# A change to a kernel

A Trainium2 kernel in raw Bass. Each change is traced through the code before it is run; then its result is given, and at the end why.

## The inputs

From the reference program:

~~~python
D_MODEL = 1024
BATCH = 1
SEQ = 512
DEPTH = 1
D_MIX = D_MODEL
D_RG = D_MIX // 2
D_SC = D_MIX - D_RG
RG_HEADS = 8
RG_HEAD_DIM = D_RG // RG_HEADS
RG_CONV = 4
RG_C = 8.0
SC_GROUPS = 8
SC_CONV = 3
D_IN_PROJ = 2 * D_RG + 3 * D_SC
N_GROUPS = 4
EXPERTS_PER_GROUP = 8
N_EXPERTS = N_GROUPS * EXPERTS_PER_GROUP
TOP_K = 2
D_EXPERT = D_MODEL // 4
LN_EPS = 1e-5
DEEPNORM_ALPHA = (2 * DEPTH) ** 0.25
DEEPNORM_BETA = (8 * DEPTH) ** -0.25
kernel_name = "hymba_rglru_shortconv_hmoe_deepnorm"
_drawn_inputs = setup_inputs
def setup_inputs(seed: int = 0) -> dict:
    key = jax.random.key(seed)
    ks = jax.random.split(key, 24)
    f32 = jnp.float32
    nrm = lambda k, shape, scale: jax.random.normal(k, shape, f32) * scale
    x = jax.random.normal(ks[0], (BATCH, SEQ, D_MODEL), f32)
    w_in = nrm(ks[1], (D_MODEL, D_IN_PROJ), D_MODEL ** -0.5)
    rg_conv_w = nrm(ks[2], (RG_CONV, D_RG), RG_CONV ** -0.5)
    rg_conv_b = nrm(ks[3], (D_RG,), 0.02)
    rg_gate_a_w = nrm(ks[4], (RG_HEADS, RG_HEAD_DIM, RG_HEAD_DIM), RG_HEAD_DIM ** -0.5)
    rg_gate_a_b = nrm(ks[5], (D_RG,), 0.02)
    rg_gate_x_w = nrm(ks[6], (RG_HEADS, RG_HEAD_DIM, RG_HEAD_DIM), RG_HEAD_DIM ** -0.5)
    rg_gate_x_b = nrm(ks[7], (D_RG,), 0.02)
    u = jax.random.uniform(ks[8], (D_RG,), f32, 0.9, 0.999)
    sq = u ** (1.0 / RG_C)
    rg_lambda = jnp.log(sq) - jnp.log1p(-sq)
    sc_conv_w = nrm(ks[9], (SC_CONV, D_SC), SC_CONV ** -0.5)
    w_out = nrm(ks[10], (D_MIX, D_MODEL), D_MIX ** -0.5) * DEEPNORM_BETA
    ln1_g = 1.0 + nrm(ks[11], (D_MODEL,), 0.02)
    ln1_b = nrm(ks[12], (D_MODEL,), 0.02)
    router_group_w = nrm(ks[13], (D_MODEL, N_GROUPS), D_MODEL ** -0.5)
    router_group_b = nrm(ks[14], (N_GROUPS,), 0.01)
    router_expert_w = nrm(ks[15], (D_MODEL, N_EXPERTS), D_MODEL ** -0.5)
    router_expert_b = nrm(ks[16], (N_EXPERTS,), 0.01)
    exp_w_gate = nrm(ks[17], (N_EXPERTS, D_MODEL, D_EXPERT), D_MODEL ** -0.5)
    exp_w_up = nrm(ks[18], (N_EXPERTS, D_MODEL, D_EXPERT), D_MODEL ** -0.5)
    exp_w_down = nrm(ks[19], (N_EXPERTS, D_EXPERT, D_MODEL), D_EXPERT ** -0.5) * DEEPNORM_BETA
    ln2_g = 1.0 + nrm(ks[20], (D_MODEL,), 0.02)
    ln2_b = nrm(ks[21], (D_MODEL,), 0.02)
    return {"x": x, "w_in": w_in, "rg_conv_w": rg_conv_w, "rg_conv_b": rg_conv_b,
            "rg_gate_a_w": rg_gate_a_w, "rg_gate_a_b": rg_gate_a_b,
            "rg_gate_x_w": rg_gate_x_w, "rg_gate_x_b": rg_gate_x_b,
            "rg_lambda": rg_lambda, "sc_conv_w": sc_conv_w, "w_out": w_out,
            "ln1_g": ln1_g, "ln1_b": ln1_b,
            "router_group_w": router_group_w, "router_group_b": router_group_b,
            "router_expert_w": router_expert_w, "router_expert_b": router_expert_b,
            "exp_w_gate": exp_w_gate, "exp_w_up": exp_w_up, "exp_w_down": exp_w_down,
            "ln2_g": ln2_g, "ln2_b": ln2_b}
def setup_inputs(seed=0):
    import zlib
    import numpy as np
    out = dict(_drawn_inputs(seed))
    spreads = {}
    factors = {'rg_gate_a_b': 36.758,
     'rg_gate_x_b': 35.302,
     'router_group_b': 18.269,
     'router_expert_b': 8.0,
     'ln2_g': 8.72,
     'ln2_b': 8.116}
    for name, (base, spread) in spreads.items():
        noise = np.random.default_rng([zlib.crc32(name.encode()), seed]).standard_normal(out[name].shape)
        drawn = base * np.exp(spread * noise) if base else spread * noise
        out[name] = __import__('jax').numpy.asarray(drawn.astype(out[name].dtype))
    for name, factor in factors.items():
        out[name] = (out[name] * factor).astype(out[name].dtype)
    return out
~~~

## The kernel

This version passes the check below. Parts that the changes do not touch are left out, as marked.

~~~python
from contextlib import ExitStack
import concourse.bass as bass
from concourse import mybir
F32 = mybir.dt.float32
F32R = mybir.dt.float32r
BF16 = mybir.dt.bfloat16
F16 = mybir.dt.float16
U32 = mybir.dt.uint32
I32 = mybir.dt.int32
ALU = mybir.AluOpType
ACT = mybir.ActivationFunctionType
AX = mybir.AxisListType.X
P = 128
BLOCK = 64
LAID = 6
RING = LAID + 2
ROWS = 2
TOP_K = 2
RG_C = 8.0
LN_EPS = 1e-5
ALPHA = 2.0 ** 0.25
# ... lines 22 to 28 left out
PIECES = 4
# ... lines 30 to 33 left out
):
    _, T, D = x.shape
# ... lines 36 to 38 left out
    N_EXP, _, F = exp_w_gate.shape
    PER_GROUP = N_EXP // N_GROUPS
    NR = N_GROUPS + N_EXP
    TT = T // P
    KT = D // P
    CT = D_RG // P
    H = D // 2
    CHUNK = 2048
# ... lines 47 to 52 left out
    MAX_OVER = TOP_K * T // BLOCK
    ITEMS = N_EXP + MAX_OVER
    assert T == 512 and D == 1024 and D_RG == D_SC == 512 and F == 256 and N_OUT == 4
    PARAMS = RG_TAPS + 4 + SC_TAPS
    P_RGW, P_RGB, P_AB, P_XB, P_LAM, P_SCW = 0, RG_TAPS, RG_TAPS + 1, RG_TAPS + 2, RG_TAPS + 3, RG_TAPS + 4
    with ExitStack() as ctx:
        base = -(-nc.sbuf_base // 64) * 64
        place = [base]
        def at(name, shape, dt, offset):
            return nc.alloc_sbuf_tensor_at(name, shape, dt, offset=offset)
        def sb(name, shape, dt=F32):
# ... lines 64 to 66 left out
            t = at(name, shape, dt, place[0])
            place[0] += -(-n // 32) * 32
            return t
        ident = sb("ident", [P, P])
# ... lines 71 to 76 left out
        wr_place = place[0]
# ... lines 78 to 80 left out
        moments = sb("moments", [P, TT, 2])
        rstd = sb("rstd", [P, TT])
        shift = sb("shift", [P, TT])
# ... lines 84 to 90 left out
        chosen_e = sb("chosen_e", [P, TOP_K, TT])
        chosen_b = sb("chosen_b", [P, TT, N_EXP], BF16)
        rank = sb("rank", [P, TOP_K * TT])
        expert = sb("expert", [P, TOP_K * TT])
# ... lines 95 to 98 left out
        obase = sb("obase", [P, TOP_K * TT])
        blk = sb("blk", [P, TOP_K * TT])
        item = sb("item", [P, TOP_K * TT])
        slot = sb("slot", [P, TOP_K * TT])
# ... lines 103 to 114 left out
        vexp = sb("vexp", [P, TT])
        wsum = sb("wsum", [P, TT])
        weight = sb("weight", [P, TOP_K, TT])
        iota_f = sb("iota_f", [P, 140])
        down4, up_slot_e = iota_f[:, 0:N_GROUPS], iota_f[:, 4:4 + N_EXP]
        up_slot = iota_f[:, 36:36 + BLOCK]
        x_place = iota_f[:, 100:100 + TOP_K * TT]
        y_place = iota_f[:, 108:108 + TOP_K * TT]
        half_no_row = iota_f[:, 116:117]
        up_block = iota_f[:, 120:120 + 1 + MAX_OVER]
        first_place = place[0]
        xres = sb("xres", [P, TT, D])
        ln_g = sb("ln_g", [P, D])
        ln_b = sb("ln_b", [P, D])
        wgu_first = at("wgu_first", [P, 2, KT, F], F32, first_place)
        wdn_first = at("wdn_first", [P, 2, D], F32, first_place + 16384)
        shared = place[0]
        xTg = [sb(f"xTg{b}", [P, 4, P]) for b in range(2)]
        gated = [sb(f"gated{b}", [BLOCK, F]) for b in range(2)]
        hid = [sb(f"hid{b}", [P, F]) for b in range(2)]
        hidT = [sb(f"hidT{b}", [P, 2, BLOCK]) for b in range(2)]
        ys = [sb(f"ys{b}", [P, H]) for b in range(ROWS)]
        xg = [sb(f"xg{b}", [P, H]) for b in (1, 0)][::-1]
        scaled = sb("scaled", [P, D])
# ... lines 139 to 144 stand in the diff
        wdn = [at(f"wdn{s}", [P, 2, D], F32, ring + s * SLOT + 16384) for s in range(LAID)]
        spare = ring + LAID * SLOT
        wgu.append(at("wgu_spare", [P, 2, KT, F], F32, spare))
        wgu.append(wgu_first)
        wdn.append(wdn_first)
        wdn.append(at("wdn_extra", [P, 2, D], F32, spare + 16384))
        assert spare + 24576 <= nc.sbuf_usable_end, (spare, nc.sbuf_usable_end)
        raw = [at(f"raw{b}", [P, CHUNK], F32, spare + 8192 * b) for b in range(2)]
        xT_hi = at("xT_hi", [P, KT, T], F32R, ring)
        xT_lo = at("xT_lo", [P, KT, T], F32R, ring + 16384)
        chan = ring + 32768
        PAD = RG_TAPS - 1
        rg_pad = [at(f"rg_pad{j}", [P, PAD + T], F32, chan + 2080 * j) for j in range(CT)]
        assert 2080 * CT <= 8320
        chan += 8320
        sc_c = [at(f"sc_c{j}", [P, T], F32, chan - 8320 + 2080 * j) for j in range(CT)]
        conv = [at(f"conv{j}", [P, T], F32, chan + 2080 * j) for j in range(CT)]
        sc_pad = [at(f"sc_pad{j}", [P, SC_TAPS - 1 + T], F32, chan + 2080 * j) for j in range(CT)]
        chan += 8320
        gr = [at(f"gr{j}", [P, T], F32, chan + 2048 * j) for j in range(CT)]
        sc_conv = [at(f"sc_conv{j}", [P, T], F32, chan + 2048 * j) for j in range(CT)]
        chan += 8192
        gi = [at(f"gi{j}", [P, T], F32, chan + 2048 * j) for j in range(CT)]
        y_sc = [at(f"y_sc{j}", [P, T], F32, chan + 2048 * j) for j in range(CT)]
# ... lines 169 to 171 left out
        assert chan <= ring + 3 * SLOT
# ... lines 173 to 178 left out
        y_rest = at("y_rest", [P, 2 * KT * P], F32R, shared_y)
        y_base = ring + 5 * SLOT + 16384
        def y_cols(lo, k, skip):
            c = skip + (lo * KT + k) * P
            return slice(c, c + P)
# ... lines 184 to 190 left out
        iota_i = at("iota_i", [P, 140], I32, y_base + 4096)
        tanh3 = at("tanh3", [P, T], F32, y_base + 2048)
        wg = at("wg", [P, CT, 2, 64], F32, shared_y + 4096)
        bias_across = at("bias_across", [P, CT, PARAMS], F32, shared_y + 6144)
        th = [tanhs[:, j, :] for j in range(3)] + [tanh3[:, :]]
        h1 = at("h1", [P, TT, D], F32, ring + SLOT)
        ln2g = at("ln2g", [P, D], F32, ring + SLOT + 16384)
        ln2b = at("ln2b", [P, D], F32, ring + SLOT + 20480)
        pair_y = [[at(f"pair_y{k}_{t}", [P, D], F32, ring + 2 * SLOT + 4096 * (TOP_K * t + k)) for k in range(TOP_K)] for t in range(TT)]
        diag = at("diag", [P, 1 + TOP_K * TT, P], F32, ring + 3 * SLOT + 8192)
        NP = TOP_K * TT
        route = shared + 9216
        chosen = at("chosen", [P, TOP_K, TT, N_EXP], F32, route)
        prod = at("prod", [P, TOP_K, TT, N_EXP], F32, route + 1024)
        masked = at("masked", [P, TT, N_EXP], F32, route + 2048)
        hot_slot = at("hot_slot", [P, NP, BLOCK], F16, shared + 4096)
        hot_x = at("hot_x", [P, NP, N_EXP], F16, shared + 5120)
        hot_y = at("hot_y", [P, NP, N_EXP], F16, shared + 5632)
        over_match = at("over_match", [P, NP, MAX_OVER], F32, route + 2048)
        over_x_hot = at("over_x_hot", [P, NP, MAX_OVER], F16, route + 2560)
        over_y_hot = at("over_y_hot", [P, NP, MAX_OVER], F16, route + 2816)
        hot_first = at("hot_first", [P, TT, BLOCK], F32, route + 2048)
        over_slot = at("over_slot", [P, NP, BLOCK], F16, wr_place)
        over_cmp = at("over_cmp", [1, MAX_OVER, N_EXP], F16, route + 3072)
# ... lines 215 to 221 stand in the diff
        def sem(name):
            return ctx.enter_context(nc.semaphore(name))
        params_in = sem("params_in")
        gates_in = sem("gates_in")
        x_in = [sem(f"x_in{q}") for q in range(PIECES)]
        raw_in = [sem(f"raw_in{b}") for b in range(2)]
        raw_first = [sem(f"raw_first{q}") for q in range(PIECES)]
        ln1_in = sem("ln1_in")
        ln2_in = sem("ln2_in")
        router_in = sem("router_in")
        gu_in = [sem(f"gu_in{s}") for s in range(RING)]
        dn_in = [sem(f"dn_in{s}") for s in range(RING)]
        over_gu_in = sem("over_gu_in")
        over_dn_in = sem("over_dn_in")
        ident_done = sem("ident_done")
        const_pool = sem("const_pool")
        const_done = sem("const_done")
        pads_zero = sem("pads_zero")
        par_turned = sem("par_turned")
        par_ready = sem("par_ready")
        x_turned = sem("x_turned")
        xT_hi_ready = sem("xT_hi_ready")
        xT_lo_ready = sem("xT_lo_ready")
# ... lines 245 to 288 left out
        weights_ready = sem("weights_ready")
# ... lines 290 to 299 left out
        gu_summed = sem("gu_summed")
# ... lines 301 to 307 left out
        pairs_in = [[sem(f"pairs_in{t}_{k}") for k in range(TOP_K)] for t in range(TT)]
        h1_in = sem("h1_in")
        diag_ready = sem("diag_ready")
# ... lines 311 to 313 left out
        moments2_ready = sem("moments2_ready")
        normed2 = sem("normed2")
        out_ready = sem("out_ready")
        out_ready_pool = sem("out_ready_pool")
        out_scaled = sem("out_scaled")
# ... lines 319 to 336 left out
        def static(i):
            return isinstance(i, int)
# ... lines 339 to 344 left out
        def gu_of(w, e):
            w = w[e:e + 1] if static(e) else w[bass.ds(e, 1)]
            return w.rearrange("a (p k) f -> p (a k f)", p=P)
        def dn_of(e):
            w = exp_w_down[e:e + 1] if static(e) else exp_w_down[bass.ds(e, 1)]
# ... lines 350 to 352 left out
        def slot_of(q):
            return q % RING
        def loads_of(q, r):
            return r + q // RING + 1
        def rounds(engine, body):
            head, turns = RING + 1, (N_EXP - 1 - (RING + 1)) // RING
            for q in range(head):
                body(q, 0)
            with engine.Fori(0, turns) as r:
                for u in range(RING):
                    body(head + u, r)
            for q in range(head + turns * RING, N_EXP):
# ... lines 365 to 370 left out
        def before(q, r):
            n = RING // ROWS
            return r * (16 * n) + 16 * (q // ROWS) if not static(r) else 16 * (r * n + q // ROWS)
# ... lines 374 to 377 left out
        def wait_free(eng, done, i, lag):
            if not static(i) or i >= lag:
# ... lines 380 to 382 left out
        def _(sp_):
            def load_x(q):
                cols = slice(q * D // PIECES, (q + 1) * D // PIECES)
                sp_.dma_start(xres[:, :, cols], x_rows_dram[:, cols].rearrange("(t p) d -> p t d", p=P)).then_inc(x_in[q], 16)
            def load_first(q):
                ks = slice(q * KT // PIECES, (q + 1) * KT // PIECES)
# ... lines 389 to 429 left out
            def used_by(q, r):
                return q + r * RING - RING
            def refill_gu(q, r):
                sp_.wait_ge(gu_summed, used_by(q, r) + 1)
                load_gu(q + r * RING, slot_of(q), gu_in[slot_of(q)])
            def refill_dn(q, r):
                sp_.wait_ge(dn_summed, used_by(q, r) + 1)
                load_dn(q + r * RING, slot_of(q), dn_in[slot_of(q)])
            head, turns = RING, (N_EXP - 1 - RING) // RING
            refill_gu(head, 0)
            with sp_.Fori(0, turns) as r:
                for u in range(RING):
                    refill_gu(head + u + 1, r)
                    refill_dn(head + u, r)
            for q in range(head + turns * RING, N_EXP):
# ... lines 445 to 448 left out
            sp_.wait_ge(gu_summed, last_of_1 + 1)
# ... lines 450 to 458 left out
            sp_.dma_start(ln2g[:, :], row(ln2_g).to_broadcast([P, D])).then_inc(ln2_in, 16)
            sp_.dma_start(ln2b[:, :], row(ln2_b).to_broadcast([P, D])).then_inc(ln2_in, 16)
# ... lines 461 to 464 left out
            for t in range(TT):
                for k in range(TOP_K):
                    src = y_pairs[2 * (k * T + t * P):2 * (k * T + (t + 1) * P), :]
                    sp_.dma_start(pair_y[t][k][:, :], src.rearrange("(p a) h -> p (a h)", a=2)).then_inc(pairs_in[t][k], 16)
            for t in range(TT - 1):
                sp_.wait_ge(out_ready_pool, t + 1)
                sp_.wait_ge(out_ready, t + 1)
                sp_.dma_start(out_rows[t * P:(t + 1) * P, :], pair_y[t][1][:, :]).then_inc(out_stored, 16)
            for h in range(2):
                sp_.wait_ge(out_ready, TT + h)
                cols = slice(h * H, (h + 1) * H)
                sp_.dma_start(out_rows[(TT - 1) * P:, cols], pair_y[TT - 1][1][:, cols]).then_inc(out_stored, 16)
            sp_.wait_ge(out_stored, 16 * (TT + 1))
        @block.gpsimd
        def _(pool):
            pool.memset(ident[:, :], 0.0).then_inc(ident_done, 1)
            pool.wait_ge(ident_done, 1)
            pool.affine_select(out=ident[:, :], in_=ident[:, :], compare_op=ALU.not_equal, fill=1.0,
# ... lines 483 to 489 left out
            for k in range(TOP_K):
                pool.iota(iota_i[:, 100 + TT * k:100 + TT * (k + 1)], pattern=[[2 * P, TT]], base=-int(NO_ROW), channel_multiplier=2).then_inc(const_pool, 1)
            pool.iota(iota_i[:, 108:116], pattern=[[2 * P, TOP_K * TT]], base=-int(NO_ROW), channel_multiplier=2).then_inc(const_pool, 1)
# ... lines 493 to 537 left out
            def scatter(b, rows):
                pool.indirect_dma_start(out=y_pairs, out_offset=bass.IndirectOffsetOnAxis(ap=rows, axis=0),
                                        in_=ys[b][:, :], in_offset=None,
                                        bounds_check=2 * TOP_K * T - 1, oob_is_err=False).then_inc(y_scattered[b], 16)
# ... lines 542 to 547 left out
                    gather(i % ROWS, x_rows[:, i + ROWS:i + ROWS + 1])
                done = i - SCATTER_LAG
                if done == 0:
                    pool.wait_ge(rows_ready, 2)
                if done >= 0:
                    pool.wait_ge(y_copied, done + 1)
                    scatter(done % ROWS, y_rows[:, done:done + 1])
            def over_rows(j):
                i, n = j + N_EXP, j * 5
                pool.wait_ge(rows_ready, 4)
                pool.wait_ge(pool_chain, n + 1)
                pool.tensor_tensor(held[:, :], held[:, :], held[:, :], ALU.mult).then_inc(pool_chain, 1)
                pool.tensor_copy(x_row_now[:, :], x_rows[:, bass.ds(i, 1)]).then_inc(pool_chain, 1)
                pool.tensor_copy(y_row_now[:, :], y_rows[:, bass.ds(i, 1)]).then_inc(pool_chain, 1)
                pool.wait_ge(pool_chain, n + 4)
                pool.wait_ge(xg_turned, i)
                pool.tensor_tensor(held[:, :], held[:, :], held[:, :], ALU.mult).then_inc(pool_chain, 1)
                gather(0, x_row_now[:, :])
                pool.wait_ge(pool_chain, n + 5)
                pool.wait_ge(y_copied, i + 1)
                pool.tensor_tensor(held[:, :], held[:, :], held[:, :], ALU.mult).then_inc(pool_chain, 1)
                scatter(0, y_row_now[:, :])
                pool.wait_ge(y_scattered[0], 16 * j + 16 + mains(0))
                pool.wait_ge(pool_chain, n + 6)
            overflow(pool, over_rows)
            pool.wait_ge(ln2_in, 32)
            for t in range(TT - 1):
                z = pair_y[t][1][:, 0:H]
                pool.wait_ge(normed2, t + 1)
                pool.tensor_tensor(z, z, ln2g[:, 0:H], ALU.mult).then_inc(out_scaled, 1)
                pool.wait_ge(out_scaled, t + 1)
                pool.tensor_tensor(z, z, ln2b[:, 0:H], ALU.add).then_inc(out_ready_pool, 1)
        @block.scalar
        def _(act):
            for n, v in enumerate((rg_conv_w, row(rg_conv_b), row(rg_gate_a_b), row(rg_gate_x_b), row(rg_lambda), sc_conv_w)):
                at_row = (P_RGW, P_RGB, P_AB, P_XB, P_LAM, P_SCW)[n]
                act.dma_start(par_rows[at_row:at_row + v.shape[0], :], v).then_inc(params_in, 16)
            def first_cols(t, q):
                return t[:, q * CHUNK // PIECES:(q + 1) * CHUNK // PIECES]
            def split_hi_first(q):
                act.wait_ge(raw_first[q], 16)
                act.activation(first_cols(w_hi[0], q), first_cols(raw[0], q), ACT.Copy).then_inc(w_hi_first if q < PIECES - 1 else w_hi_ready, 1)
            def split_hi(c):
                act.wait_ge(raw_in[c % 2], 16 * (c // 2 + c % 2))
                if c == N_CHUNKS - 1:
                    act.wait_ge(w_lo_ready, c)
                elif c >= HL:
                    chunks_used(act, c - HL + 1)
                act.activation(w_hi[c][:, :], raw[c % 2][:, :], ACT.Copy).then_inc(w_hi_ready, 1)
            for k in range(KT):
                if k % (KT // PIECES) == 0:
                    split_hi_first(k * PIECES // KT)
                act.wait_ge(x_turned, k + 1)
                act.activation(xT_hi[:, k, :], psum[k][:, :], ACT.Copy).then_inc(xT_hi_ready, 1)
            def evacuate(c, func, dst):
                for n in range(2):
                    act.wait_ge(projected, 2 * c + n + 1)
                    act.activation(dst[2 * (c % 2) + n], psum[(2 * c + n) % 4][:, :], func).then_inc(act_evacuated, 1)
            def y_split_hi(k, src):
                act.wait_ge(y_ready, k + 1)
                dst, parts = y_tiles(0, k), by_tiles(src)
                act.activation(dst[0], parts[0], ACT.Copy)
                act.activation(dst[1], parts[1], ACT.Copy).then_inc(y_hi_ready, 1)
# ... lines 611 to 614 left out
            act.activation(sp[:, 1, :], sp[:, 0, :], ACT.Exp, scale=-1.0).then_inc(lam_exp, 1)
            pad_dst = [t[:, PAD:PAD + T] for t in rg_pad]
            for s in range(N_CHUNKS - 2):
                split_hi(s + 2)
                if s in (1, 2):
                    evacuate(s - 1, ACT.Copy, pad_dst)
                if s in (3, 4):
                    evacuate(s - 1, ACT.Gelu_apprx_tanh, [gelu_g[:, j, :] for j in range(CT)])
                if s in (4, 5):
                    if s == 5:
                        act.wait_ge(xc_ready, CT)
                        evacuate(s - 1, ACT.Copy, [t[:, :] for t in sc_c])
                    for j in range(2 * s - 8, 2 * s - 6):
                        act.wait_ge(gates_summed, j + 1)
                        for which, dst, at_bias in ((0, gr[j], P_AB), (1, gi[j], P_XB)):
                            src = slice(64 * which, 64 * which + 64)
                            for q in range(2):
                                bias = (par if q == which else bias_across)[src, j, at_bias:at_bias + 1]
                                act.activation(dst[64 * q:64 * q + 64, :], psum[4 + 2 * (j % 2) + q][src, :], ACT.Sigmoid, bias=bias).then_inc(gates_ready, 1)
# ... lines 634 to 637 left out
                if s == 6:
                    evacuate(s - 1, ACT.Copy, [t[:, :] for t in sc_c])
                if s == 5:
                    act.wait_ge(c8_ready, 1)
                    for j in range(CT):
                        act.wait_ge(gates_ready, 4 * j + 2)
                        act.activation(th[j], gr[j][:, :], ACT.Tanh, scale=nc8[:, j:j + 1]).then_inc(act_chain, 1)
                        act.wait_ge(act_chain, j + 1)
                        act.activation(gr[j][:, :], gr[j][:, :], ACT.Exp, scale=c8[:, j:j + 1]).then_inc(decay_in, 1)
# ... lines 647 to 652 left out
            def copy_h1T(t):
                for n in range(2):
                    act.wait_ge(h1_turned, 2 * t + n + 1)
                    if t >= 2:
                        act.wait_ge(logits_summed, t - 1)
                    act.activation(h1T[t % 2][:, 4 * n:4 * n + 4, :], psum[4 + 2 * (t % 2) + n][:, :], ACT.Copy).then_inc(h1T_ready, 1)
            for t in range(TT):
                act.wait_ge(var_ready, t + 1)
                act.activation(rstd[:, t:t + 1], rstd[:, t:t + 1], ACT.Sqrt).then_inc(dev_ready, 1)
                if t >= 1:
                    copy_h1T(t - 1)
            copy_h1T(TT - 1)
            act.wait_ge(gdiff_ready, 2)
            act.activation(gexp[:, :, :], gexp[:, :, :], ACT.Exp).then_inc(gexp_ready, 1)
            act.activation(vexp[:, :], vdiff[:, :], ACT.Exp).then_inc(gexp_ready, 1)
            def gate(i, b, lag):
                act.wait_ge(gu_summed, i + 1)
                wait_free(act, hid_ready, i, lag)
                act.activation(gated[b][:, :], psum[2 + b][0:BLOCK, 0:F], ACT.Silu).then_inc(gated_ready, 1)
            def copy_y(i, b, yb, scattered):
                act.wait_ge(dn_summed, i + 1)
                if not static(scattered) or scattered > 0:
                    act.wait_ge(y_scattered[yb], scattered)
# ... lines 676 to 682 stand in the diff
                if q >= 1:
                    copy_main_y(q - 1, r)
            rounds(act, act_item)
            copy_main_y(N_EXP - 1, 0)
            def act_over(j):
# ... lines 688 to 698 stand in the diff
                if t < TT - 1:
                    act.wait_ge(moments2_ready, t + 1)
                    act.activation(pair_y[t][1][:, 0:H], z_of(t, 0), ACT.Identity,
                                   bias=shift[:, t:t + 1], scale=rstd[:, t:t + 1]).then_inc(normed2, 1)
        @block.tensor
        def _(pe):
            def keep_busy(bank, n):
                for _ in range(n):
                    pe.transpose(bank[:, 0:P], ident[:, :], ident[:, :])
            pe.wait_ge(ident_done, 2)
            keep_busy(psum[7], WARM_UP_START)
            def turn_x_columns(q):
                pe.wait_ge(x_in[q], 16)
                for k in range(q * KT // PIECES, (q + 1) * KT // PIECES):
                    for t in range(TT):
                        mm = pe.transpose(psum[k][:, t * P:(t + 1) * P], xres[:, t, k * P:(k + 1) * P], ident[:, :])
                    mm.then_inc(x_turned, 1)
            turn_x_columns(0)
            def products(dst, a_hi, a_lo, b_hi, b_lo, start, stop):
                pe.matmul(dst, a_hi, b_hi, start=start, stop=False)
                pe.matmul(dst, a_hi, b_lo, start=False, stop=False)
                return pe.matmul(dst, a_lo, b_hi, start=False, stop=stop)
            for c in range(N_IN):
                hi, lo = (w[c][:, :].rearrange("p (k n) -> p k n", k=KT) for w in (w_hi, w_lo))
                if c == 0:
                    for q in range(PIECES):
                        if q < PIECES - 1:
                            pe.wait_ge(w_hi_first, q + 1)
                            pe.wait_ge(w_lo_first, q + 1)
# ... lines 728 to 756 left out
                if c == 0:
                    pe.wait_ge(params_in, 16 * 6)
                    for j in range(CT):
                        pe.transpose(psum[7][:, j * PARAMS:(j + 1) * PARAMS], par_rows[:, j * P:(j + 1) * P], ident[0:PARAMS, 0:PARAMS])
                    for j in range(CT):
                        for q in range(2):
                            other = j * P + 64 * (1 - q)
                            mm = pe.matmul(psum[7][64 * q:64 * q + 64, (CT + j) * PARAMS:(CT + j + 1) * PARAMS],
                                           par_rows[:, other:other + 64], ident[0:PARAMS, 0:PARAMS], start=True, stop=True)
                    mm.then_inc(par_turned, 1)
                if c in (3, 4):
                    pe.wait_ge(gates_in, 32)
                    for j in range(2 * c - 6, 2 * c - 4):
# ... lines 770 to 772 left out
                        for q in range(2):
                            h = slice(64 * q, 64 * q + 64)
# ... lines 775 to 799 left out
            def turn_h1(t, halves=(0, 1)):
                if t >= 2:
                    pe.wait_ge(h1T_ready, 2 * (t - 1))
                for n in halves:
                    pe.wait_ge(h1_ready, 2 * t + n + 1)
                    for k in range(4):
                        cols = xres[:, t, n * H:(n + 1) * H].rearrange("p (m j) -> p j m", j=4)[:, k, :]
                        mm = pe.transpose(psum[4 + 2 * (t % 2) + n][:, k * P:(k + 1) * P], cols, ident[:, :])
                    mm.then_inc(h1_turned, 1)
            def router(t):
                if t == 0:
                    pe.wait_ge(router_in, 16 * 4)
                for k in range(KT):
                    if k % 4 == 0:
                        pe.wait_ge(h1T_ready, 2 * t + k // 4 + 1)
                    for q in range(2):
                        toks = slice(64 * q, 64 * q + 64)
# ... lines 817 to 847 left out
            def take_first(n, tiles):
                for t in tiles:
                    if n == 0:
                        pe.wait_ge(first_hot, t + 1)
                    for h in range(2):
                        mm = pe.matmul(psum[4 + n][h * BLOCK:(h + 1) * BLOCK, 0:F], hot_first[:, t, :],
                                       halves_of(xres[:, t, h * H:(h + 1) * H], n), start=t == 0, stop=t == TT - 1)
# ... lines 855 to 858 left out
            def turn_first(n):
                pe.wait_ge(first_copied, n + 1)
                for j in (2 * n, 2 * n + 1):
                    rows = xg[0][:, :].rearrange("p (m j) -> p j m", j=4)[:, j, :]
                    mm = pe.transpose(psum[0][:, j * P:(j + 1) * P], rows, ident[:, :])
# ... lines 864 to 867 left out
            def turn_x(i, b, g, lag, filled, count):
                pe.wait_ge(filled, count)
                wait_free(pe, xTg_ready, i, lag)
                for j in range(4):
                    rows = xg[g][:, :].rearrange("p (m j) -> p j m", j=4)[:, j, :]
                    mm = pe.transpose(psum[b][:, j * P:(j + 1) * P], rows, ident[:, :])
                mm.then_inc(xg_turned, 1)
            def gate_up(i, s, b, lag, loads):
# ... lines 876 to 884 left out
                mm.then_inc(gu_summed, 1)
# ... lines 886 to 893 left out
            def turn_hid(i, b, lag):
                pe.wait_ge(hid_ready, i + 1)
                wait_free(pe, hidT_ready, i, lag)
                for j in range(2):
                    cols = hid[b][:, :].rearrange("p (m j) -> p j m", j=2)[:, j, :]
                    mm = pe.transpose(psum[4 + b][:, j * P:(j + 1) * P], cols, ident[:, :])
                mm.then_inc(hid_turned, 1)
            def down(i, s, b, lag, loads):
# ... lines 902 to 904 left out
                for j in range(2):
                    for n in range(2):
                        mm = pe.matmul(psum[6 + b][BLOCK * n:BLOCK * n + BLOCK, :], hidT[b][:, j, :],
                                       wdn[s][:, j, n * H:(n + 1) * H], start=j == 0, stop=j == 1)
                mm.then_inc(dn_summed, 1)
            def turn_main_x(q, r):
                turn_x(q + r * RING, q % 2, q % ROWS, 2, x_gathered[q % ROWS], gathered(q, r))
            def main_down(q, r):
                down(q + r * RING, slot_of(q), q % 2, 2, loads_of(q, r))
            def pe_item(q, r):
                if q > 1 and (not static(r) or q + 1 < N_EXP):
                    turn_main_x(q + 1, r)
                if q == 0:
# ... lines 918 to 923 left out
                    gate_up_first((2, 3)).then_inc(gu_summed, 1)
# ... lines 925 to 928 left out
                gate_up(q + r * RING, slot_of(q), q % 2, 2, loads_of(q, r))
# ... lines 930 to 938 left out
                turn_hid(q + r * RING, q % 2, 2)
# ... lines 940 to 952 left out
            pe.wait_ge(diag_ready, 1)
            for t in range(TT):
                for h in range(2):
                    pe.matmul(psum[2 * t + h][:, :], diag[:, 0, :], in_order(h1[:, t, :])[:, h * H // 8:(h + 1) * H // 8], start=True, stop=False)
            pe.wait_ge(diag_ready, 1 + TOP_K * TT)
            for t in range(TT):
                last = 0 if t < DVE_ADDED else TOP_K - 1
                for k in range(last + 1):
                    pe.wait_ge(pairs_in[t][k], 16)
                    for h in range(2):
                        mm = pe.matmul(psum[2 * t + h][:, :], diag[:, 1 + TOP_K * t + k, :], pair_y[t][k][:, h * H:(h + 1) * H],
# ... lines 964 to 967 left out
        def _(dve_):
# ... lines 969 to 974 left out
            def split_lo(c):
                v.wait_ge(w_hi_ready, c + 1)
                v.tensor_tensor(w_lo[c][:, :], raw[c % 2][:, :], w_hi[c][:, :], ALU.subtract).then_inc(w_lo_ready, 1)
            def step(ins):
                chain[0] += 1
                ins.then_inc(dve, 1)
            def before_last():
                v.wait_ge(dve, chain[0] - 1)
            def split_lo_first(q):
                cols = slice(q * CHUNK // PIECES, (q + 1) * CHUNK // PIECES)
# ... lines 985 to 988 left out
                v.tensor_tensor(w_lo[0][:, cols], raw[0][:, cols], w_hi[0][:, cols], ALU.subtract).then_inc(w_lo_first if q < PIECES - 1 else w_lo_ready, 1)
            for k in range(KT):
# ... lines 991 to 993 left out
                v.tensor_tensor(xT_lo[:, k, :], psum[k][:, :], xT_hi[:, k, :], ALU.subtract).then_inc(xT_lo_ready, 1)
# ... lines 995 to 1002 left out
            link(v.tensor_scalar(tmp, e, 2.0, None, ALU.add))
# ... lines 1004 to 1007 left out
            for n in range(LOG_TERMS - 1, 0, -1):
                link(v.scalar_tensor_tensor(out=ser, in0=ser, scalar=1.0 / (2 * n + 1), in1=q2, op0=ALU.add, op1=ALU.mult))
            link(v.scalar_tensor_tensor(out=ser, in0=ser, scalar=1.0, in1=q, op0=ALU.add, op1=ALU.mult))
            link(v.tensor_scalar(tmp, lam, -1.0, 0.0, ALU.mult, ALU.max))
            link(v.scalar_tensor_tensor(out=tmp, in0=ser, scalar=2.0, in1=tmp, op0=ALU.mult, op1=ALU.add))
            link(v.tensor_scalar(nc8[:, :], tmp, RG_C, None, ALU.mult))
            v.tensor_scalar(c8[:, :], tmp, -RG_C, None, ALU.mult).then_inc(c8_ready, 1)
            def taps(dst, src, j, first, n, bias, done=None):
                w = lambda i: par[:, j, first + i:first + i + 1]
                if bias is None:
                    link(v.tensor_scalar(dst, src(n - 1), w(n - 1), None, ALU.mult))
                else:
                    link(v.tensor_scalar(dst, src(n - 1), w(n - 1), bias, ALU.mult, ALU.add))
                for i in range(n - 1):
                    ins = v.scalar_tensor_tensor(out=dst, in0=src(i), scalar=w(i), in1=dst, op0=ALU.mult, op1=ALU.add)
# ... lines 1023 to 1030 left out
            def drive(j):
# ... lines 1032 to 1035 left out
                v.scalar_tensor_tensor(out=m, in0=m, scalar=1.0, in1=th[j], op0=ALU.add, op1=ALU.mult).then_inc(drive_sq, 1)
            def recurrence(j):
# ... lines 1038 to 1040 left out
                link(v.tensor_tensor_scan(m, a, u, 0.0, ALU.mult, ALU.add))
# ... lines 1042 to 1053 left out
            def y_split_lo(k, src):
                v.wait_ge(y_hi_ready, k + 1)
                hi, dst, parts = y_tiles(0, k), y_tiles(1, k), by_tiles(src)
                v.tensor_tensor(dst[0], parts[0], hi[0], ALU.subtract)
                v.tensor_tensor(dst[1], parts[1], hi[1], ALU.subtract).then_inc(y_lo_ready, 1)
# ... lines 1059 to 1089 left out
            def residual(n):
                h, t = divmod(n, TT)
                part = xres[:, t, h * H:(h + 1) * H]
                v.wait_ge(mixed, n + 1)
                link(v.scalar_tensor_tensor(out=part, in0=part, scalar=ALPHA, in1=psum[(4, 0)[h] + t][:, :], op0=ALU.mult, op1=ALU.add))
                link(v.bn_stats(stats[:, t, h, :], part))
            def take_moments(t, var_done):
                link(v.bn_aggr(moments[:, t, :], stats[:, t, :, :]))
                v.tensor_scalar(rstd[:, t:t + 1], moments[:, t, 1:2], LN_EPS, None, ALU.add).then_inc(var_done, 1)
            def take_logits(t):
                v.wait_ge(logits_summed, t + 1)
                v.tensor_tensor(logits[:, t, :], psum[t][:, 0:NR], rbias[:, :], ALU.add).then_inc(routed, 1)
# ... lines 1102 to 1104 left out
            for t in range(TT):
                residual(TT + t)
                take_moments(t, var_ready)
                link(v.scalar_tensor_tensor(out=scaled[:, :], in0=xres[:, t, :], scalar=moments[:, t, 0:1], in1=ln_g[:, :], op0=ALU.subtract, op1=ALU.mult))
                v.wait_ge(dev_ready, t + 1)
                link(v.reciprocal(rstd[:, t:t + 1], rstd[:, t:t + 1]))
                for h in range(2):
                    part = xres[:, t, h * H:(h + 1) * H]
                    v.scalar_tensor_tensor(out=part.rearrange("p (m j) -> p m j", j=4), in0=dealt(scaled, h), scalar=rstd[:, t:t + 1], in1=dealt(ln_b, h),
                                           op0=ALU.mult, op1=ALU.add).then_inc(h1_ready, 1)
# ... lines 1115 to 1118 left out
            EARLY, LATE = slice(0, TT - 1), TT - 1
# ... lines 1120 to 1125 left out
            def choose(ts):
                n = 1 if isinstance(ts, int) else TT - 1
                ts = slice(ts, ts + 1) if isinstance(ts, int) else ts
                return v.tensor_tensor(chosen[:, :, ts, :], up_slot_e.unsqueeze(1).unsqueeze(1).to_broadcast([P, TOP_K, n, N_EXP]),
                                       chosen_e[:, :, ts].unsqueeze(3).to_broadcast([P, TOP_K, n, N_EXP]), ALU.is_equal)
# ... lines 1131 to 1138 left out
            link(v.tensor_scalar(ghot[:, EARLY, :], ghot[:, EARLY, :], -1.0, FAR, ALU.add, ALU.mult))
            link(v.tensor_tensor(by_group(masked[:, EARLY, :]), by_group(logits[:, EARLY, N_GROUPS:NR]),
                                 ghot[:, EARLY, :].unsqueeze(3).to_broadcast([P, TT - 1, N_GROUPS, PER_GROUP]), ALU.add))
            for t in range(TT - 1):
                step(largest(t))
# ... lines 1144 to 1147 left out
            step(v.tensor_reduce(gmax[:, LATE:TT], g_late, AX, ALU.max))
            step(places(0))
            before_last()
            step(v.scalar_tensor_tensor(out=key_late, in0=g_late, scalar=gmax[:, LATE:TT], in1=down4, op0=ALU.is_equal, op1=ALU.mult))
            step(places(1))
            before_last()
            step(v.tensor_reduce(gkmax[:, LATE:TT], key_late, AX, ALU.max))
            step(places(2))
            before_last()
            step(v.tensor_scalar(ghot[:, LATE, :], key_late, gkmax[:, LATE:TT], -1.0, ALU.is_equal, ALU.add))
            v.wait_ge(dve, chain[0])
            step(v.scalar_tensor_tensor(out=by_group(masked[:, LATE:TT, :])[:, 0, :, :], in0=ghot[:, LATE, :].unsqueeze(2).to_broadcast([P, N_GROUPS, PER_GROUP]),
                                        scalar=FAR, in1=by_group(logits[:, LATE:TT, N_GROUPS:NR])[:, 0, :, :], op0=ALU.mult, op1=ALU.add))
            step(v.tensor_copy(chosen_e[:, :, EARLY], place8[:, EARLY, 0:TOP_K].rearrange("p t k -> p k t")))
            before_last()
            link(largest(LATE))
            step(places(LATE))
            step(choose(EARLY))
            before_last()
            link(v.tensor_copy(chosen_e[:, :, LATE:TT], place8[:, LATE:TT, 0:TOP_K].rearrange("p t k -> p k t")))
            link(choose(LATE))
            v.tensor_tensor(chosen_b[:, :, :], chosen[:, 0, :, :], chosen[:, 1, :, :], ALU.add).then_inc(chosen_ready, 1)
            v.tensor_tensor(gexp[:, :, :], g_logits, gmax[:, :].unsqueeze(2).to_broadcast([P, TT, N_GROUPS]), ALU.subtract).then_inc(gdiff_ready, 1)
            v.tensor_tensor(vdiff[:, :], top8[:, :, 1], top8[:, :, 0], ALU.subtract).then_inc(gdiff_ready, 1)
# ... lines 1172 to 1175 left out
            counts = psum[0][:, 0:TT * N_EXP].rearrange("p (t e) -> p t e", t=TT).unsqueeze(1).to_broadcast([P, TOP_K, TT, N_EXP])
# ... lines 1177 to 1181 left out
            link(v.tensor_reduce(rank[:, :], pairs(prod[:, :, :, :]), AX, ALU.add))
            v.tensor_tensor(hot_slot[:, :, :], up_slot.unsqueeze(1).to_broadcast([P, NP, BLOCK]), per_pair(rank[:, :], BLOCK), ALU.is_equal).then_inc(hot_ready, 1)
            v.tensor_tensor(hot_y[:, :, :], pairs(chosen[:, :, :, :]), per_pair(y_place, N_EXP), ALU.mult).then_inc(hot_ready, 1)
            def copy_xT(i, b, lag):
                v.wait_ge(xg_turned, i + 1)
                wait_free(v, gu_summed, i, lag)
                v.tensor_copy(xTg[b][:, :, :], psum[b][:, :].rearrange("p (j m) -> p j m", j=4)).then_inc(xTg_ready, 1)
            down_half = (BLOCK - 1) / (2.0 * BLOCK)
            step(v.tensor_scalar(extra[:, :], totals, 1.0 / BLOCK, -1.0 / BLOCK - down_half, ALU.mult, ALU.add))
            step(v.tensor_scalar(blk[:, :], rank[:, :], 1.0 / BLOCK, -down_half, ALU.mult, ALU.add))
            before_last()
            step(v.tensor_scalar(extra[:, :], extra[:, :], RNE, -RNE, ALU.add, ALU.add))
            before_last()
            step(v.tensor_scalar(blk[:, :], blk[:, :], RNE, -RNE, ALU.add, ALU.add))
# ... lines 1196 to 1202 left out
            v.tensor_scalar(x_rows[:, 0:N_EXP], psum[1][:, 0:N_EXP], half_no_row, None, ALU.add).then_inc(rows_ready, 1)
# ... lines 1204 to 1211 left out
            step(v.tensor_scalar(extra[:, :], extra[:, :], 0.0, None, ALU.max))
            step(v.scalar_tensor_tensor(out=slot[:, :], in0=blk[:, :], scalar=-float(BLOCK), in1=rank[:, :], op0=ALU.mult, op1=ALU.add))
            before_last()
            link(v.tensor_tensor_scan(extra_sum[:, :], extra[:, :], zeros[:, :], 0.0, ALU.add, ALU.add))
            link(v.tensor_tensor(extra_base[:, :], extra_sum[:, :], extra[:, :], ALU.subtract))
            link(v.tensor_tensor(pairs(prod[:, :, :, :]), pairs(chosen[:, :, :, :]), extra_base[:, :].unsqueeze(1).to_broadcast([P, NP, N_EXP]), ALU.mult))
            link(v.tensor_reduce(obase[:, :], pairs(prod[:, :, :, :]), AX, ALU.add))
            link(v.tensor_tensor(item[:, :], obase[:, :], blk[:, :], ALU.add))
            link(v.scalar_tensor_tensor(out=item[:, :], in0=blk[:, :], scalar=0.0, in1=item[:, :], op0=ALU.is_gt, op1=ALU.mult))
            v.wait_ge(table_summed, 2)
            v.tensor_scalar(y_rows[:, 0:N_EXP], psum[6][:, 0:N_EXP], half_no_row, None, ALU.add).then_inc(rows_ready, 1)
# ... lines 1223 to 1228 left out
            def find_over():
# ... lines 1230 to 1232 left out
                link(v.tensor_reduce(over_exp[:, :], over_cmp[:, :, :], AX, ALU.add))
                link(v.tensor_copy(over_exp_i[:, :], over_exp[:, :]))
            def take_over():
                v.wait_ge(over_summed, 1)
                v.tensor_scalar(x_rows[:, N_EXP:ITEMS], psum[3][:, 0:MAX_OVER], half_no_row, None, ALU.add).then_inc(rows_ready, 1)
                v.tensor_scalar(y_rows[:, N_EXP:ITEMS], psum[3][:, MAX_OVER:2 * MAX_OVER], half_no_row, None, ALU.add).then_inc(rows_ready, 1)
            def take_weights():
                v.wait_ge(gexp_ready, 2)
                link(v.tensor_reduce(gsum[:, :], gexp[:, :, :], AX, ALU.add))
                link(v.tensor_scalar(wsum[:, :], vexp[:, :], 1.0, None, ALU.add))
                link(v.tensor_tensor(wsum[:, :], wsum[:, :], gsum[:, :], ALU.mult))
                link(v.reciprocal(weight[:, 0, :], wsum[:, :]))
                v.tensor_tensor(weight[:, 1, :], weight[:, 0, :], vexp[:, :], ALU.mult).then_inc(weights_ready, 1)
# ... lines 1246 to 1253 left out
            def dve_item(q, r):
                i = q + r * RING
                if not static(r) or q + 1 < N_EXP:
                    copy_xT(i + 1, (q + 1) % 2, 2)
                if q == 0:
                    match_over()
                if q == 2:
                    take_over()
                if q == 3:
                    take_weights()
                make_hid(i, q % 2, 2)
                if q == 1:
                    find_over()
                copy_hidT(i, q % 2, 2)
            rounds(v, dve_item)
            def dve_over(j):
                i = j + N_EXP
                copy_xT(i, 0, 1)
                make_hid(i, 0, 1)
                copy_hidT(i, 0, 1)
            overflow(v, dve_over)
            v.wait_ge(ln2_in, 32)
            for t in range(TT):
                if t < DVE_ADDED:
# ... lines 1278 to 1284 stand in the diff
                    v.wait_ge(z_summed, 2 * t + h + 1)
                    step(v.bn_stats(stats[:, t, h, :], z_of(t, h)))
                v.wait_ge(dve, chain[0])
                link(v.bn_aggr(moments[:, t, :], stats[:, t, :, :]))
# ... lines 1289 to 1305 stand in the diff
        "router_expert_w", "router_expert_b", "exp_w_gate", "exp_w_up", "exp_w_down", "ln2_g", "ln2_b"]
def kernel(**inputs):
    import numpy as _np
    import concourse.bacc as _bacc
    from concourse import mybir as _mybir
    from concourse.bass_utils import run_bass_kernel_spmd as _run
    nc = _bacc.Bacc("TRN2", target_bir_lowering=False, num_devices=1, dynamic_dma_scratch_size=4096)
    arrays, args = {}, []
    for name in _INS:
        a = _np.ascontiguousarray(inputs[name])
        arrays[f"in_{name}"] = a
        args.append(nc.dram_tensor(f"in_{name}", a.shape, _mybir.dt.from_np(a.dtype), kind="ExternalInput").ap())
    shape = tuple(inputs["x"].shape)
    args.append(nc.dram_tensor("out_0", shape, _mybir.dt.float32, kind="ExternalOutput").ap())
    hybrid_moe_layer(nc, *args)
    r = _run(nc, [arrays], core_ids=[0])
    return r.results[0]["out_0"]
~~~

## The check

Each version is built for the chip and then run in the instruction-level simulator with its race detector on. The run must end, and the outputs must be finite and agree with the reference within bounds. A version can fail by a data race, a semaphore race, a deadlock, NaN or inf, wrong values, a read of memory that it has not written, or a refusal by the build. The simulator fills memory that was never written with NaN and refuses most reads of bytes that still belong to an earlier tile. The race detector takes semaphore waits and drains, with what follows from them, as order. Queue order serves between TensorE's matmuls and transposes, except in the row-tile case below; on another engine it does not order a compute instruction's write after an earlier compute instruction's read, whatever the distance. It also counts as data races, when nothing orders them, two engines on one PSUM bank and 32-partition quadrant, reads included; two matmuls from different row tiles of one tiling mode into one bank and quadrant; and two Pool instructions in which different Q7 cores both read or both write the same 16 partitions, the cores being counted from each operand's start partition. A wait on an engine's compute instruction covers its earlier compute instructions. Most reads of SBUF or PSUM bytes last written under another tensor's name are refused, padding included.

## Change 1, to the kernel above

~~~diff
--- before.py
+++ after.py
@@ -139,6 +139,7 @@
         gelu_g = at("gelu_g", [P, CT, T], F32, shared)
         h1T = [at(f"h1T{b}", [P, KT, P], F32, shared + 4096 * b) for b in range(2)]
         shared_y = shared + 8192
+        assert place[0] - shared_y >= 8192
         ring = place[0]
         SLOT = 24576
         wgu = [at(f"wgu{s}", [P, 2, KT, F], F32, ring + s * SLOT) for s in range(LAID)]
@@ -215,7 +216,7 @@
         assert wr_place + NP * BLOCK * 2 <= wr_place + KT * NR * 4
         DVE_ADDED = 1
         def z_of(t, h):
-            return pair_y[t][1][:, h * H:(h + 1) * H] if t < DVE_ADDED else psum[2 * t + h][:, :]
+            return psum[2 * t + h][:, :]
         h1_rows = nc.dram_tensor("h1_rows", (2 * T, H), F32, kind="Internal").ap()
         y_pairs = nc.dram_tensor("y_pairs", (2 * TOP_K * T, H), F32, kind="Internal").ap()
         psum = [ctx.enter_context(nc.psum_tensor(f"bank{b}", [P, 512], F32)) for b in range(8)]
@@ -676,7 +677,16 @@
                 act.activation(ys[yb][:, :], psum[6 + b][:, :], ACT.Copy).then_inc(y_copied, 1)
             def copy_main_y(q, r):
                 copy_y(q + r * RING, q % 2, q % ROWS, before(q, r))
+            def make_diagonals():
+                act.wait_ge(gu_summed, 4 + 3 * RING)
+                act.activation(diag[:, 0, :], ident[:, :], ACT.Copy, scale=ALPHA).then_inc(diag_ready, 1)
+                act.wait_ge(weights_ready, 1)
+                for t in range(TT):
+                    for k in range(TOP_K):
+                        act.activation(diag[:, 1 + TOP_K * t + k, :], ident[:, :], ACT.Copy, scale=weight[:, k, t:t + 1]).then_inc(diag_ready, 1)
             def act_item(q, r):
+                if static(r) and q == N_EXP - 1:
+                    make_diagonals()
                 if static(r) and q == 0:
                     act.wait_ge(table_summed, 2)
                 gate(q + r * RING, q % 2, 2)
@@ -688,11 +698,6 @@
                 gate(j + N_EXP, 0, 1)
                 copy_y(j + N_EXP, 0, 0, 16 * j + mains(0))
             overflow(act, act_over)
-            act.activation(diag[:, 0, :], ident[:, :], ACT.Copy, scale=ALPHA).then_inc(diag_ready, 1)
-            act.wait_ge(weights_ready, 1)
-            for t in range(TT):
-                for k in range(TOP_K):
-                    act.activation(diag[:, 1 + TOP_K * t + k, :], ident[:, :], ACT.Copy, scale=weight[:, k, t:t + 1]).then_inc(diag_ready, 1)
             for t in range(TT):
                 act.wait_ge(var2_ready, t + 1)
                 act.activation(rstd[:, t:t + 1], rstd[:, t:t + 1], ACT.Sqrt).then_inc(dev2_ready, 1)
@@ -1278,7 +1283,7 @@
                     v.wait_ge(pairs_in[t][1], 16)
                     for h in range(2):
                         v.wait_ge(z_summed, 2 * t + h + 1)
-                        step(v.scalar_tensor_tensor(out=z_of(t, h), in0=z_of(t, h), scalar=weight[:, 1, t:t + 1], in1=psum[2 * t + h][:, :],
+                        step(v.scalar_tensor_tensor(out=z_of(t, h), in0=pair_y[t][1][:, h * H:(h + 1) * H], scalar=weight[:, 1, t:t + 1], in1=z_of(t, h),
                                                     op0=ALU.mult, op1=ALU.add))
                     v.wait_ge(dve, chain[0])
                 for h in range(2):
@@ -1289,17 +1294,15 @@
                 v.tensor_scalar(rstd[:, t:t + 1], moments[:, t, 1:2], LN_EPS, None, ALU.add).then_inc(var2_ready, 1)
                 halves = (0, 1) if t == TT - 1 else (1,)
                 for h in halves:
-                    cols = slice(h * H, (h + 1) * H)
-                    step(v.scalar_tensor_tensor(out=pair_y[t][1][:, cols], in0=z_of(t, h), scalar=moments[:, t, 0:1],
-                                                in1=ln2g[:, cols], op0=ALU.subtract, op1=ALU.mult))
+                    step(v.scalar_tensor_tensor(out=z_of(t, h), in0=z_of(t, h), scalar=moments[:, t, 0:1],
+                                                in1=ln2g[:, h * H:(h + 1) * H], op0=ALU.subtract, op1=ALU.mult))
                 v.wait_ge(dev2_ready, t + 1)
                 link(v.reciprocal(rstd[:, t:t + 1], rstd[:, t:t + 1]))
                 if t < TT - 1:
-                    v.scalar_tensor_tensor(out=shift[:, t:t + 1], in0=moments[:, t, 0:1], scalar=-1.0, in1=rstd[:, t:t + 1],
-                                           op0=ALU.mult, op1=ALU.mult).then_inc(moments2_ready, 1)
+                    v.tensor_scalar(shift[:, t:t + 1], moments[:, t, 0:1], rstd[:, t:t + 1], -1.0, ALU.mult, ALU.mult).then_inc(moments2_ready, 1)
                 for h in halves:
-                    z = pair_y[t][1][:, h * H:(h + 1) * H]
-                    v.scalar_tensor_tensor(out=z, in0=z, scalar=rstd[:, t:t + 1], in1=ln2b[:, h * H:(h + 1) * H],
+                    cols = slice(h * H, (h + 1) * H)
+                    v.scalar_tensor_tensor(out=pair_y[t][1][:, cols], in0=z_of(t, h), scalar=rstd[:, t:t + 1], in1=ln2b[:, cols],
                                            op0=ALU.mult, op1=ALU.add).then_inc(out_ready, 1)
 _INS = ["x", "w_in", "rg_conv_w", "rg_conv_b", "rg_gate_a_w", "rg_gate_a_b", "rg_gate_x_w", "rg_gate_x_b",
         "rg_lambda", "sc_conv_w", "w_out", "ln1_g", "ln1_b", "router_group_w", "router_group_b",
~~~

### Trace

1. The diff, hunk by hunk.
 - A build assert is added: `place[0] - shared_y >= 8192`.
 - `z_of(t, h)` becomes `psum[2 * t + h]` for every t, so tile 0 moves from `pair_y[0][1]` to banks 0 and 1.
 - ACT: `make_diagonals` (writes `diag`, waits `gu_summed` and `weights_ready`, increments `diag_ready`) is called in `act_item` at q = 31.
 - ACT: the same diag block is removed from after `overflow(act, act_over)`.
 - DVE, t = 0: the add reads `pair_y[0][1]` and bank h, and writes bank h.
 - DVE tail: the ln2g product is written in place to `z_of`, `shift` comes from `tensor_scalar`, and the last op reads PSUM and writes `pair_y[t][1]`.

2. The assert. From `shared`, the bytes are xTg 2×2048, gated 2×1024, hid 2×1024, hidT 2×512, ys 2×2048, xg 2×2048 and scaled 4096, together 21504. `shared_y` is shared + 8192, so 13312 remain, which is at least 8192. The build goes through this line.

3. Where diag lives. It starts at `ring + 3 * SLOT + 8192` and has 9×128×4 = 4608 bytes, so it covers 8192 to 12800 of slot 3. `wgu[3]` takes 0 to 16384 of that slot and `wdn[3]` begins at 16384, so of these two only `wgu[3]` overlaps. `pair_y` covers 32768 bytes from `ring + 2 * SLOT`, ending at `ring + 3 * SLOT + 8192`, exactly where diag starts.

4. Could diag be written while `wgu[3]` is still to be read or loaded? Items in slot 3 are 3, 11, 19 and 27; the next would be 35, past 31. PE increments `gu_summed` once per item, on its last gate/up matmul, so item 27 brings it to 28. The wait is `4 + 3 * RING` = 4 + 24 = 28. The Trainium skill states that matmuls complete in program order, so every PE read of item 27's weights in `wgu[3]` is over. Its load had also landed, and the refill for item 27 is the last main-loop one to that slot. The main loop closes on this wait.

5. Do overflow items load slot 3 after item 31? The overflow loads and their slot are in lines left out. The printed `sp_.wait_ge(gu_summed, last_of_1 + 1)` concerns slot 1, which h1 occupies. No printed line places an overflow load in slot 3, so this stays an unproved risk and not a finding.

6. When is `make_diagonals` traced? `rounds` has head = 9 and turns = (32 − 1 − 9)//8 = 2. The head runs q = 0 to 8, the Fori covers items 9 to 24 with a non-static r, and the tail covers q = 25 to 31. The call requires static r and q = 31, so it occurs once, in the tail (whose body is left out, but `copy_main_y(N_EXP - 1, 0)` uses the absolute index). `diag_ready` gets 1 + 8 = 9, and PE waits for 1 and then for `1 + TOP_K * TT` = 9. The count agrees.

7. Can the moved waits block? ACT's gate for item 30 already waited for `gu_summed` 31, so 28 is met. `weights_ready` is raised by `take_weights` in DVE item 3, and DVE never needs ACT's item 31 to get there. No cycle is formed. `weight[:, 0, :]` is written by a linked instruction before the one that increments, so waiting for 1 covers both halves. `ident` was read by PE long before, and ACT waited on `x_turned` behind that.

8. Neighbours of the moved block on ACT. Before it stands item 30's work, after it `gate(31, ...)`, which uses banks 2 + b and `gated`. The diag copies are SBUF to SBUF and touch neither. Removing the later block removes the `weights_ready` wait there, but ACT has already made it earlier in its stream. The remaining tail reads `rstd`, `shift` and `z_of` under its own waits.

9. Tile 0's add on DVE. It has in0 in SBUF, in1 in bank h, out in bank h, and a per-partition scalar in SBUF. The Trainium skill allows a VectorE instruction one tensor input from PSUM and 4-byte writes there; all tensors are fp32 and only in1 is PSUM. The elements coincide, so the in-place form is elementwise. `z_summed` ≥ 2t+h+1 precedes it, and `pairs_in[0][1]` covers in0. PE's later matmuls go to banks 2 to 7 or, for h = 0, bank 1.

10. Next on DVE: `v.wait_ge(dve, chain[0])`, then bn_stats on banks 0 and 1. This wait makes the writes visible and also ends the reads of `pair_y[0][1]`. After bn_stats, another `v.wait_ge(dve, chain[0])` comes before bn_aggr. Thus the new in-place write of `z_of(t, h)` comes after a finished read of that bank by bn_stats, for t = 0, 1, 2 (h = 1) and t = 3 (h = 0, 1). That is where an unordered write after read could have stood.

11. The in-place product has in0 in PSUM, in1 = ln2g in SBUF and its scalar in SBUF; one PSUM tensor again. Its `step` is followed by `link(v.reciprocal(...))`. The definition of `link` is left out, but its uses show that it waits on the chain after its instruction, as bn_aggr's result is read at once by the next line. The chain count includes the product's step, so the last op reads finished PSUM data.

12. Does ACT collide with DVE on a bank? ACT reads `z_of(t, 0)`, bank 2t, after `moments2_ready` ≥ t+1. DVE's earlier accesses to bank 2t precede that increment. Afterwards DVE touches bank 2t+1 and then 2t+2 and up. For t = 0: ACT bank 0, DVE bank 1 then 2. For t = 2: ACT bank 4, DVE bank 5 then 6. For t = 3 ACT does not read; DVE alone uses 6 and 7. PE left bank 2t before `z_summed` reached 2t+1. No pair meets on one bank.

13. Does ACT read the intended values? For t < 3 `halves` is (1,), so bank 2t is not overwritten by the ln2g product, and ACT sees the raw sum. `rstd·z + shift` followed by Pool's gain and bias gives the same normalisation.

14. `shift`: `tensor_scalar(shift, mean, rstd, -1.0, mult, mult)` gives −mean·rstd, as before. It mixes a pointer scalar and an immediate, the form the `ghot[:, LATE, :]` line uses. rstd is linked beforehand, and each t has its own column.

15. Writes to `pair_y[t][1]`. DVE writes columns of h = 1 (both for t = 3) after PE's last read, through `z_summed`; for tile 0 the only reader was DVE's own add, closed in step 10. ACT writes h = 0 after `moments2_ready`, which follows `z_summed` 2t+2. Every column of each row is still written before its store: `out_ready` counts 1, 1, 1, 2, and the stores wait for t+1 and TT+h, those of t < 3 also for `out_ready_pool` ≥ t+1.

16. Weighing. The riskiest new access is the early write of diag into slot 3, closed by `act.wait_ge(gu_summed, 4 + 3 * RING)` for all main items; the in-place PSUM product is closed by the `dve` waits. What remains is the unseen overflow slot. The forecast is that the version passes.

Verdict before the run: it passes the check (chance of passing: 88 in 100).

### Result

The version passed the check. It also gave the right result on a Trainium2 chip.

## Why change 1 passed

A near version failed with a data race:

~~~text
PsumBankConflict: PSUM bank conflict (core 0): Activation READ(bank1) and the earlier DVE READ(bank1) both use PSUM bank 1, partitions 0-31, and nothing orders them: the earlier instruction is DVE instruction #339 and engine Activation is only synchronized with DVE instructions through #338.
[cut]
~~~

From that version to this one (the hunks that bear on the fault; 2 others are left out):

~~~diff
--- before.py
+++ after.py
@@ -215,5 +216,4 @@
         assert wr_place + NP * BLOCK * 2 <= wr_place + KT * NR * 4
         DVE_ADDED = 1
-        POOL_COLS = 640
         def z_of(t, h):
             return psum[2 * t + h][:, :]
@@ -705,6 +705,4 @@
                     act.wait_ge(moments2_ready, t + 1)
                     act.activation(pair_y[t][1][:, 0:H], z_of(t, 0), ACT.Identity,
-                                   bias=shift[:, t:t + 1], scale=rstd[:, t:t + 1]).then_inc(normed2, 1)
-                    act.activation(pair_y[t][1][:, H:POOL_COLS], z_of(t, 1)[:, 0:POOL_COLS - H], ACT.Identity,
                                    bias=shift[:, t:t + 1], scale=rstd[:, t:t + 1]).then_inc(normed2, 1)
         @block.tensor
@@ -1295,17 +1293,15 @@
                 link(v.bn_aggr(moments[:, t, :], stats[:, t, :, :]))
                 v.tensor_scalar(rstd[:, t:t + 1], moments[:, t, 1:2], LN_EPS, None, ALU.add).then_inc(var2_ready, 1)
-                parts = ((0, 0), (1, 0)) if t == TT - 1 else ((1, POOL_COLS - H),)
-                for h, skip in parts:
-                    cols = slice(h * H + skip, (h + 1) * H)
-                    z = z_of(t, h)[:, skip:H]
-                    step(v.scalar_tensor_tensor(out=z, in0=z, scalar=moments[:, t, 0:1],
-                                                in1=ln2g[:, cols], op0=ALU.subtract, op1=ALU.mult))
+                halves = (0, 1) if t == TT - 1 else (1,)
+                for h in halves:
+                    step(v.scalar_tensor_tensor(out=z_of(t, h), in0=z_of(t, h), scalar=moments[:, t, 0:1],
+                                                in1=ln2g[:, h * H:(h + 1) * H], op0=ALU.subtract, op1=ALU.mult))
                 v.wait_ge(dev2_ready, t + 1)
                 link(v.reciprocal(rstd[:, t:t + 1], rstd[:, t:t + 1]))
                 if t < TT - 1:
                     v.tensor_scalar(shift[:, t:t + 1], moments[:, t, 0:1], rstd[:, t:t + 1], -1.0, ALU.mult, ALU.mult).then_inc(moments2_ready, 1)
-                for h, skip in parts:
-                    cols = slice(h * H + skip, (h + 1) * H)
-                    v.scalar_tensor_tensor(out=pair_y[t][1][:, cols], in0=z_of(t, h)[:, skip:H], scalar=rstd[:, t:t + 1], in1=ln2b[:, cols],
+                for h in halves:
+                    cols = slice(h * H, (h + 1) * H)
+                    v.scalar_tensor_tensor(out=pair_y[t][1][:, cols], in0=z_of(t, h), scalar=rstd[:, t:t + 1], in1=ln2b[:, cols],
                                            op0=ALU.mult, op1=ALU.add).then_inc(out_ready, 1)
 _INS = ["x", "w_in", "rg_conv_w", "rg_conv_b", "rg_gate_a_w", "rg_gate_a_b", "rg_gate_x_w", "rg_gate_x_b",
~~~

The easiest place to break is the DVE tail, because after this change its last operation reads PSUM: `in0=z_of(t, h)`. That read follows the `moments2_ready` increment, so nothing orders it against the ACT instruction which that increment releases. What keeps them apart is the bank split. ACT reads only `z_of(t, 0)`, bank 2t; with `halves = (0, 1) if t == TT - 1 else (1,)` DVE then reads bank 2t+1, and banks from 2t+2 up for later tiles. For t = 3 ACT reads nothing.

The near version cut the work at `POOL_COLS = 640` instead of at H = 512. ACT also read `z_of(t, 1)[:, 0:POOL_COLS - H]`, 128 columns of bank 2t+1, while DVE read `z_of(t, h)[:, skip:H]` of the same bank. For t = 0 that is bank 1, as in the message. The message says ACT is synchronized through DVE #338, likely the `shift` instruction that increments `moments2_ready`; #339 is then likely the final DVE read just after it. Disjoint columns do not help. The deciding rule is in the Trainium skill's PSUM page and in the check: two engines may not meet on one bank and quadrant, reads included.

The in-place product is kept after `bn_stats` by `v.wait_ge(dve, chain[0])`.

The trace in hindsight. Step 12 decided it: it set ACT's bank 2t against DVE's bank 2t+1 and later ones, tile by tile, and that split is what the near version lost. 

Step 11 rests on the left-out definition of `link`, inferred from its uses. Steps 5 and 16 leave the slot of overflow loads open, since those lines are left out. Step 6 relies on the unprinted body of the tail in `rounds`. The pass settles the early `diag` write and the in-place PSUM product for the inputs tried; whether overflow items ran is not shown.

To carry over. When a tail operation shared between two engines starts reading PSUM in place of SBUF, list for each tile the bank that each engine reads after the releasing semaphore. When nothing orders the two engines, a split by columns inside one bank and quadrant is a conflict even between two reads; a split at the bank edge is not.
